# A change to a kernel

A Trainium2 kernel in raw Bass for eight cores. Each change is traced through the code before it is run; then its result is given, and at the end why.

## The inputs

From the reference program:

~~~python
D_MODEL = 1024
BATCH = 32
SEQ = 2048
DEPTH = 2
N_MIXERS = 2
N_MEM = 256
HG_HEADS = 8
HG_DK = D_MODEL // HG_HEADS
HG_DV = D_MODEL // HG_HEADS
D_MIX = HG_HEADS * HG_DV
HG_CHUNK = 16
CONV_WIDTH = 3
XA_HEADS = 4
XA_DH = 128
D_XA = XA_HEADS * XA_DH
D_IN = 4 * D_MIX + D_XA
D_CAT = D_MIX + D_XA
N_HGRN = (DEPTH + 1) // 2
N_CONV = DEPTH // 2
DN_ALPHA = (2 * DEPTH) ** 0.25
DN_BETA = (8 * DEPTH) ** -0.25
LN_EPS = 1e-5
RMS_EPS = 1e-5
kernel_name = "hgrn2_shortconv_memxattn_deepnorm_hybrid"
def setup_inputs(seed: int = 0) -> dict:
    key = jax.random.key(seed)
    ks = jax.random.split(key, 14)
    f32 = jnp.float32
    x = jax.random.normal(ks[0], (BATCH, SEQ, D_MODEL), f32)
    mem = jax.random.normal(ks[1], (BATCH, N_MEM, D_MODEL), f32)
    w_in = jax.random.normal(ks[2], (DEPTH, D_MODEL, D_IN), f32) * D_MODEL ** -0.5
    w_out = jax.random.normal(ks[3], (DEPTH, D_CAT, D_MODEL), f32) * (D_CAT ** -0.5 * DN_BETA)
    ln_g = 1.0 + 0.02 * jax.random.normal(ks[4], (DEPTH, D_MODEL), f32)
    ln_b = 0.02 * jax.random.normal(ks[5], (DEPTH, D_MODEL), f32)
    hgrn_lb_logits = 0.1 * jax.random.normal(ks[6], (N_HGRN + 1, D_MIX), f32)
    hgrn_norm_w = 1.0 + 0.02 * jax.random.normal(ks[7], (N_HGRN, HG_DV), f32)
    conv_w = jax.random.normal(ks[8], (N_CONV, CONV_WIDTH, D_MIX), f32) * CONV_WIDTH ** -0.5
    mem_ln_g = 1.0 + 0.02 * jax.random.normal(ks[9], (D_MODEL,), f32)
    mem_ln_b = 0.02 * jax.random.normal(ks[10], (D_MODEL,), f32)
    w_mem_kv = jax.random.normal(ks[11], (D_MODEL, 2 * D_XA), f32) * D_MODEL ** -0.5
    return {"x": x, "mem": mem, "w_in": w_in, "w_out": w_out, "ln_g": ln_g, "ln_b": ln_b,
            "hgrn_lb_logits": hgrn_lb_logits, "hgrn_norm_w": hgrn_norm_w, "conv_w": conv_w,
            "mem_ln_g": mem_ln_g, "mem_ln_b": mem_ln_b, "w_mem_kv": w_mem_kv}
~~~

## The kernel

This version passes the check below. Parts that the changes do not touch are left out, as marked.

~~~python
import numpy as np
from contextlib import ExitStack
import concourse.bass as bass
import concourse.mybir as mybir
from concourse.bass_utils import run_bass_kernel_spmd
F32 = mybir.dt.float32
BF16 = mybir.dt.bfloat16
AF = mybir.ActivationFunctionType
ALU = mybir.AluOpType
D = 1024
DIN = 4608
NMEM = 256
ST = 512
ALPHA = 4.0 ** 0.25
LN_EPS = 1e-5
RMS_EPS = 1e-5
XA_SCALE = 128.0 ** -0.5
NCORES = 8
RING = "ABCD"
BANKS = RING + "EFGH"
NPARTS = 9
NRES = 3
KEYS_BY_DMA = 24
PROBS_BY_DMA = 24
ROWS_BY_DMA = 2
CASTING = 24
CAT_SLOTS = {"h": 12, "x0": 5, "c": 11, "x1": 5}
class Queue:
    def __init__(self, eng):
        self.eng = eng
        self.met = {}
    def wait_ge(self, sem, value):
        if value > self.met.get(sem.name, 0):
            self.eng.wait_ge(sem, value)
            self.met[sem.name] = value
class Fills:
    def __init__(self):
        self.count = {b: 0 for b in BANKS}
        self.number = {}
        self.bank = {}
        self.turn = 0
    def next(self, bank, name):
        if bank is None:
            bank = RING[self.turn % len(RING)]
            self.turn += 1
        self.bank[name] = bank
        self.number[name] = self.count[bank]
        self.count[bank] += 1
        return bank, self.number[name]
SEMS = (
    ["full_" + b for b in BANKS] + ["drained_" + b for b in BANKS]
    + ["consts", "eps", "mhalf", "ident", "fresh", "zero", "params", "affine", "lng0", "lng1", "lbl", "lbp", "convw", "normw", "lbsig"]
    + ["mem_in0", "mem_in1", "mstat", "mvar", "mlog", "mrstd", "mneg", "mnorm", "mscale", "mtb", "ktok", "xtb0", "xtb1"]
    + [f"stage{i}" for i in range(9)] + ["recast", "bounce0", "bounce1", "wo_back0", "wo_back1"] + [f"x_raw{c}" for c in range(8)] + ["x_first0", "x_first1"]
    + [f"{n}{i}" for n in ("part", "back") for i in range(NPARTS)] + [f"wo_load{i}" for i in range(4)]
    + [f"{n}{i}" for n in ("x_res", "stored") for i in range(NRES)] + ["x_in0", "x_in1"]
    + ["lf", "en", "ed", "dgx", "rs", "rsg", "sq", "scan", "rho", "dsub", "carry", "dgd", "rho0", "ktb", "qtb", "ub", "state",
       "halo_in", "halo_out", "cv0", "cv1", "cv2", "mgate", "conv",
       "xmax", "xrec", "xp", "xpt", "lnst", "lnag", "lneps", "lnlog", "lnrstd", "lnc", "lnout", "xbb"]
)
class Kernel:
    def __init__(self, nc, es, nseq, slen):
        self.nc, self.nseq, self.slen = nc, nseq, slen
        self.nsub = slen // ST
        self.nsb = nseq * self.nsub
        self.nunits = 8 * self.nsb
        self.nsteps = self.nunits + 18
        self.sem = {n: es.enter_context(nc.semaphore(n)) for n in SEMS}
        self.fills = Fills()
        self.part_no = {}
        self.read_no = {}
        self.tile_no = {}
        self.tile_of_step = {}
        self.mtiles = 2 * nseq
        self.groups = [(0, 1)] + [(a, min(a + 2, nseq)) for a in range(1, nseq, 2)]
        for s in range(self.nsteps):
            for part in self.parts(s):
                self.part_no[part] = len(self.part_no)
            if s == PROBS_BY_DMA:
                self.by_pe_count = len(self.read_no)
            if self.memory_read(s):
                self.read_no[self.memory_read(s)] = len(self.read_no)
            if self.out_tile(s):
                self.tile_of_step[s] = len(self.tile_no)
                self.tile_no[self.out_tile(s)] = len(self.tile_no)
        self.tiles = list(self.tile_no)
        self.heads_list = list(self.read_no)
        self.part_list = list(self.part_no)
        self.cast_list = []
        begins = {}
        for s in range(self.nsteps):
            begins[s] = len(self.cast_list)
            self.cast_list += self.unit_casts(s) + self.other_casts(s)
        self.cast_no = {part: f for f, part in enumerate(self.cast_list)}
        self.stage_of, self.stage_turn, self.stage_before = [], [], []
        last, turns = {}, {}
        for f in range(len(self.cast_list)):
            if f < begins[8]:
                t = (0, 1, 5, 6, 7, 2, 3, 4)[f % 8]
            elif f < begins[15]:
                t = (0, 5, 6, 7)[f % 4]
            elif f < begins[18]:
                t = (0, 5, 6, 7, 8)[f % 5]
            else:
                t = (0, 1, 7, 8)[f % 4]
            self.stage_of.append(t)
            self.stage_before.append(last.get(t))
            turns[t] = turns.get(t, 0) + 1
            self.stage_turn.append(turns[t])
            last[t] = f
        self.stage_last = last
        self.bounce_after = max(f for f in range(begins[8]) if self.stage_of[f] == 1) + 1
        self.loads_of, self.backs_of = {}, {}
        loads, backs = [0] * NPARTS, [0] * NPARTS
        for part, n in self.part_no.items():
            r = n % NPARTS
            if part not in self.cast_no:
                loads[r] += 1
                self.loads_of[part] = loads[r]
            elif self.goes_back(part):
                backs[r] += 1
                self.backs_of[part] = backs[r]
        self.wo_loads, self.wo_fresh = {}, {}
        loads, layer = 0, 0
        for l, sb, tt in self.tiles:
            if tt == 0:
                self.wo_fresh[l, sb] = l != layer
                loads, layer = loads + (l != layer), l
                self.wo_loads[l, sb] = loads
    def has_unit(self, u):
        return 0 <= u < self.nunits
    def memory_read(self, s):
        it, j = divmod(s, 8)
        l, sb, h = (1, it - 2, j) if j < 4 else (0, it, j - 4)
        return (l, sb, h) if 0 <= sb < self.nsb else None
    def out_tile(self, s):
        it, j = divmod(s, 8)
        l, sb, tt = (1, it - 3, j + 2) if j < 2 else (0, it - 1, j - 2) if j < 6 else (1, it - 2, j - 6)
        return (l, sb, tt) if 0 <= sb < self.nsb else None
    def is_short(self, s):
        return self.has_unit(s) and not self.out_tile(s)
    def memory_parts(self, s):
        if 2 <= s <= 5:
            return [("k", 0, s - 2), ("w", 0, s - 2)]
        if 11 <= s <= 14 and self.nseq > 1:
            return [("k", 1, s - 11), ("w", 1, s - 11)]
        return []
    def part_groups(self, part):
        return range(1, len(self.groups)) if part[1] else (0,)
    def rows_by_pe(self, s):
        tile = self.out_tile(s - 1)
        return tile[1:] if tile and tile[0] == 0 and tile[1] < ROWS_BY_DMA else None
    def group_of(self, sq):
        return (sq + 1) // 2
    def memory_rows(self, s, after=0):
        s -= after
        if s == 0:
            return 1
        if 3 <= s and s - 1 < self.mtiles:
            return s - 1
        return None
    def memory_columns(self, n):
        return self.memT[0][:, :, n * 128:(n + 1) * 128] if n < 2 else self.memT[1][:, :, (n - 2) * 128:(n - 1) * 128]
    def group_columns(self, g):
        a, b = self.groups[g]
        return self.memT[0] if g == 0 else self.memT[1][:, :, (a - 1) * 256:(b - 1) * 256]
    def out_pieces(self, s):
        if 1 <= s < 5:
            return [("o", 0, s - 1)]
        if 5 <= s < 9:
            return [("o", 0, 2 * s - 6), ("o", 0, 2 * s - 5)]
        if 10 <= s < 18:
            n = s - 10
            return [("o", 1, i) for i in range((3 * n + 1) // 2, (3 * n + 4) // 2)]
        return []
    def unit_parts(self, s):
        return [(0, s, a) for a in (1, 0, 3, 2)] if self.has_unit(s) else []
    def other_parts(self, s):
        out = []
        if self.memory_read(s):
            l, sb, h = self.memory_read(s)
            out += [(l, 8 * sb + h, 4)]
        out += self.memory_parts(s)
        if self.has_unit(s - 14):
            out += [(1, s - 14, a) for a in (0, 1, 2, 3)]
        return out
    def parts(self, s):
        return self.unit_parts(s) + self.other_parts(s)
    def is_cast(self, part):
        if part[0] in ("k", "w"):
            return part[1] == 0
        return part[1] < (8 if part[0] else 16)
    def goes_back(self, part):
        return self.is_cast(part) and (part[0] != 0 or part[1] >= 8)
    def home(self, part):
        if part[0] in ("k", "w"):
            return (part[0], 0, part[2])
        return part[0], part[1] % 8 + (0 if part[0] else 8), part[2]
    def unit_casts(self, s):
        return [part for part in self.unit_parts(s) if self.is_cast(part)]
    def other_casts(self, s):
        return self.out_pieces(s) + [part for part in self.other_parts(s) if self.is_cast(part)]
    def ready(self, part):
        if part in self.cast_no:
            return self.sem["recast"], self.cast_no[part] + 1
        return self.sem[f"part{self.part_no[part] % NPARTS}"], 16 * self.loads_of[part]
    def written_back(self, part):
        return self.sem[f"back{self.part_no[part] % NPARTS}"], 16 * self.backs_of[part]
    def full(self, *name):
        f = self.fills
        return self.sem["full_" + f.bank[name]], f.number[name] + 1
    def drained(self, *name):
        f = self.fills
        return self.sem["drained_" + f.bank[name]], f.number[name] + 1
    def drain(self, *name):
        return self.sem["drained_" + self.fills.bank[name]]
    def psum(self, *name):
        return self.bank[self.fills.bank[name]]
    def cat(self, kind, n):
        return self.cats[kind][:, n % CAT_SLOTS[kind], :]
    def sb(self, es, name, shape, dt):
        return es.enter_context(self.nc.sbuf_tensor(name, list(shape), dt))
    def ps(self, es, name, shape, dt):
        return es.enter_context(self.nc.psum_tensor(name, list(shape), dt))
def io_tensors(k):
    nc, nt = k.nc, k.nseq * k.slen
    k.x_d = nc.dram_tensor("x", [nt, D], F32, kind="ExternalInput").ap()
    k.xt_d = nc.dram_tensor("xt", [8, 128, nt], F32, kind="ExternalInput").ap()
    k.mem_d = nc.dram_tensor("mem", [k.nseq * NMEM, D], F32, kind="ExternalInput").ap()
    k.win_d = nc.dram_tensor("w_in", [2, 36, 128, D], F32, kind="ExternalInput").ap()
    k.wout_d = nc.dram_tensor("w_out", [2, 12, 128, D], F32, kind="ExternalInput").ap()
    k.lng_d = nc.dram_tensor("ln_g", [2, D], F32, kind="ExternalInput").ap()
    k.lnb_d = nc.dram_tensor("ln_b", [2, D], F32, kind="ExternalInput").ap()
    k.lbl_d = nc.dram_tensor("hgrn_lb_logits", [128, 2, 8], F32, kind="ExternalInput").ap()
    k.nw_d = nc.dram_tensor("hgrn_norm_w", [128, 1], F32, kind="ExternalInput").ap()
    k.cw_d = nc.dram_tensor("conv_w", [128, 3, 8], F32, kind="ExternalInput").ap()
    k.mg_d = nc.dram_tensor("mem_ln_g", [1, D], F32, kind="ExternalInput").ap()
    k.mb_d = nc.dram_tensor("mem_ln_b", [1, D], F32, kind="ExternalInput").ap()
    k.wkv_d = nc.dram_tensor("w_mem_kv", [8, 128, D], F32, kind="ExternalInput").ap()
    k.y_d = nc.dram_tensor("y", [nt, D], F32, kind="ExternalOutput").ap()
    k.winB = nc.dram_tensor("winB", [2, 36, 128, D], BF16, kind="Internal").ap()
    k.woutB = nc.dram_tensor("woutB", [2, 12, 128, D], BF16, kind="Internal").ap()
    k.wkvB = nc.dram_tensor("wkvB", [8, 128, D], BF16, kind="Internal").ap()
    k.x1_d = nc.dram_tensor("x1", [nt, D], F32, kind="Internal").ap()
def weight_rows(part):
    if part[0] == "o":
        return part
    if part[0] in ("k", "w"):
        return "kv", 0, part[2] + (4 if part[0] == "w" else 0)
    l, u, a = part
    return "in", l, 32 + u % 8 if a == 4 else 4 * (u % 8) + a
def weights_f32(k, part):
    kind, l, row = weight_rows(part)
    return k.wout_d[l, row, :, :] if kind == "o" else k.wkv_d[row, :, :] if kind == "kv" else k.win_d[l, row, :, :]
def weights_bf16(k, part):
    kind, l, row = weight_rows(part)
    return k.woutB[l, row, :, :] if kind == "o" else k.wkvB[row, :, :] if kind == "kv" else k.winB[l, row, :, :]
def tiles(k, es):
    k.ident = k.sb(es, "ident", [128, 128], BF16)
    k.ones = k.sb(es, "ones", [128, 128], BF16)
    k.cmask = k.sb(es, "cmask", [128, 128], F32)
    k.lng = [k.sb(es, f"lng{l}", [128, D], F32) for l in range(2)]
    k.lnb = [k.sb(es, f"lnb{l}", [128, D], F32) for l in range(2)]
    k.KT = k.sb(es, "KT", [128, 4, k.nseq * 256], BF16)
    k.VV = k.sb(es, "VV", [128, 2 * k.nseq, 512], BF16)
    k.lbl = k.sb(es, "lbl", [128, 2, 8], F32)
    k.lbp = k.sb(es, "lbp", [128, 3, 8], F32)
    k.convw = k.sb(es, "convw", [128, 3, 8], F32)
    k.normw = k.sb(es, "normw", [128, 1], F32)
    k.mhalf = k.sb(es, "mhalf", [128, 1], F32)
    k.lneps = k.sb(es, "lneps", [128, 1], F32)
    k.rmseps = k.sb(es, "rmseps", [128, 1], F32)
    k.mstat = k.sb(es, "mstat", [128, 2, 6], F32)
    k.mmv = k.sb(es, "mmv", [128, 4], F32)
    k.wp = [k.sb(es, f"wp{i}", [128, 8, 128], BF16) for i in range(NPARTS)]
    k.xTa = [k.sb(es, f"xTa{i}", [128, 8, ST], BF16) for i in range(2)]
    k.W = [k.sb(es, f"W{h}", [128, 128], F32) for h in range(8)]
    k.bcar = k.sb(es, "bcar", [128, 8], F32)
    k.rho = k.sb(es, "rho", [128, 8, 5], F32)
    k.dg = [k.sb(es, f"dg{i}", [128, 8], F32) for i in range(2)]
    k.halo = k.sb(es, "halo", [128, 8, 2], F32)
    k.lnst = [k.sb(es, f"lnst{i}", [128, 2, 6], F32) for i in range(2)]
    k.lnmv = [k.sb(es, f"lnmv{i}", [128, 6], F32) for i in range(2)]
    k.wo = k.sb(es, "wo", [128, 2, 12, ST], BF16)
    k.xTb = [k.sb(es, f"xTb{i}", [128, 8, ST], BF16) for i in range(2)]
    k.xbb = [k.sb(es, f"xbb{i}", [128, D], BF16) for i in range(2)]
    k.xres = [k.sb(es, f"xres{i}", [128, D], F32) for i in range(NRES)]
    k.cats = {n: k.sb(es, "cat_" + n, [128, CAT_SLOTS[n], ST], BF16) for n in ("h", "x0")}
    late = k.sb(es, "cat_late", [128, CAT_SLOTS["c"] + CAT_SLOTS["x1"], ST], BF16)
    k.cats["c"], k.cats["x1"] = late[:, 0:CAT_SLOTS["c"], :], late[:, CAT_SLOTS["c"]:, :]
    k.stg = k.sb(es, "stg", [128, D], F32)
    k.bounce = [k.lnb[1][:, i * 512:(i + 1) * 512].bitcast(BF16) for i in range(2)]
    k.stage = [k.lng[1][:], k.lnb[1][:]] + [t[:] for t in k.xres]
    k.stage += [k.xTb[1][:, 4 * i:4 * i + 4, :].rearrange("p a f -> p (a f)").bitcast(F32) for i in range(2)] + [k.stg[:]]
    k.stage += [late[:, 7:11, :].rearrange("p a f -> p (a f)").bitcast(F32)]
    k.thf = k.sb(es, "thf", [128, ST], F32)
    k.qf = k.sb(es, "qf", [128, ST], F32)
    k.lf = k.sb(es, "lf", [128, ST], F32)
    k.Dt = k.sb(es, "Dt", [128, ST], F32)
    k.En = k.sb(es, "En", [128, ST], F32)
    k.rs = k.En
    k.gf = [k.sb(es, f"gf{i}", [128, ST], F32) for i in range(2)]
    k.vb = [k.sb(es, f"vb{i}", [128, ST], BF16) for i in range(2)]
    k.qtb = [k.sb(es, f"qtb{i}", [128, ST], BF16) for i in range(2)]
    k.ktb = k.sb(es, "ktb", [128, ST], BF16)
    k.ktok = k.sb(es, "ktok", [128, ST], BF16)
    k.Ab = k.sb(es, "Ab", [128, ST], BF16)
    k.Ub = k.sb(es, "Ub", [128, ST], BF16)
    k.sqb = k.sb(es, "sqb", [128, ST], BF16)
    k.zab = k.sb(es, "zab", [128, 2 * ST], F32)
    k.zaf, k.bcp = k.zab[:, 0:ST], k.zab[:, ST:2 * ST]
    k.ub = k.sb(es, "ub", [128, ST + 2], F32)
    k.sgcv = k.sb(es, "sgcv", [128, 2 * ST], F32)
    k.sg, k.cv = k.sgcv[:, 0:ST], k.sgcv[:, ST:2 * ST]
    k.mlg, k.mlb = k.zab[:, :], k.sgcv[:, :]
    k.mtb = k.ub[:, 0:ST].bitcast(BF16)
    k.memT = [k.xTb[0][:, 0:4, :].rearrange("p a f -> p (a f)").rearrange("p (k f) -> p k f", k=8),
              late[:, 0:12, :].rearrange("p a f -> p (a f)").rearrange("p (k f) -> p k f", k=8)]
    k.mt = [late[:, 12:16, :].rearrange("p a f -> p (a f)").bitcast(F32), k.xTb[0][:, 4:8, :].rearrange("p a f -> p (a f)").bitcast(F32)]
    k.qx = k.sb(es, "qx", [128, ST], BF16)
    k.nmx = k.sb(es, "nmx", [128, 4], F32)
    k.den = k.sb(es, "den", [128, 4], F32)
    k.rden = k.sb(es, "rden", [128, 4], F32)
    k.E = k.sb(es, "E", [128, 4, 256], F32)
    k.P = k.sb(es, "P", [128, 4, 256], BF16)
    k.PT = k.sb(es, "PT", [128, 4, 2, 128], BF16)
    k.xraw = [t[:] for t in (k.thf, k.qf, k.lf, k.Dt, k.En, k.gf[0], k.gf[1])] + [k.E[:, 2:4, :].rearrange("p a m -> p (a m)")]
    k.bank = {b: k.ps(es, "pb" + b, [128, ST], F32) for b in BANKS}
def projection(k, part):
    if part[0] in ("k", "w"):
        return part[0] * 2, part[1] * (k.nseq // 2), part[2]
    l, u, a = part
    if a == 4:
        return ("xq", l, u // 8, u % 8)
    return (("zq", "zf", "v", "zg"), ("za", "zb", "zc", "zs"))[l][a], u
def tensor_program(k, pe):
    T, S, F = k.nc.tensor, k.sem, k.fills
    def open_bank(b, *name):
        b, n = F.next(b, name)
        pe.wait_ge(S["drained_" + b], n)
        return k.bank[b], S["full_" + b]
    def weights(part):
        pe.wait_ge(*k.ready(part))
        return k.wp[k.part_no[part] % NPARTS]
    def project(part, xT):
        p, full = open_bank(None, *projection(k, part))
        wp = weights(part)
        for kc in range(8):
            if part == (0, 0, 1):
                pe.wait_ge(S[f"x_first{kc % 2}"], kc // 2 + 1)
            mm = T.matmul(p[:], lhsT=wp[:, kc, :], rhs=xT[:, kc, :], start=(kc == 0), stop=(kc == 7))
        mm.then_inc(full, 1)
    def project_rows(part, xT):
        p, full = open_bank(None, *projection(k, part))
        wp = weights(part)
        for c in range(4):
            cs = slice(c * 128, (c + 1) * 128)
            for kc in range(8):
                mm = T.matmul(p[:, cs], lhsT=xT[:, kc, cs], rhs=wp[:, kc, :], start=(kc == 0), stop=(kc == 7))
        mm.then_inc(full, 1)
    def memory_transposes(n):
        p, full = open_bank("E", "mt", n)
        pe.wait_ge(S["ident"], 1)
        pe.wait_ge(S["mtb"], n + 1)
        pb = p[:].bitcast(BF16).rearrange("p (k t) -> p k t", k=8)
        for kc in range(8):
            mm = T.transpose(out=pb[:, kc, :], in_=k.mtb[:, kc * 128:(kc + 1) * 128], identity=k.ident[:])
        mm.then_inc(full, 1)
    def memory_keys(part):
        wp = weights(part)
        for g in k.part_groups(part):
            cols = k.group_columns(g)
            n = cols.shape[2]
            p, full = open_bank(None, "kk", g, part[2])
            pe.wait_ge(*k.drained("mt", 2 * k.groups[g][1] - 1))
            for kc in range(8):
                mm = T.matmul(p[:, 0:n], lhsT=wp[:, kc, :], rhs=cols[:, kc, :], start=(kc == 0), stop=(kc == 7))
            mm.then_inc(full, 1)
    def memory_values(part):
        wp = weights(part)
        for g in k.part_groups(part):
            cols = k.group_columns(g)
            p, full = open_bank(None, "ww", g, part[2])
            pe.wait_ge(*k.drained("mt", 2 * k.groups[g][1] - 1))
            for mc in range(cols.shape[2] // 128):
                cs = slice(mc * 128, (mc + 1) * 128)
                for kc in range(8):
                    mm = T.matmul(p[:, cs], lhsT=cols[:, kc, cs], rhs=wp[:, kc, :], start=(kc == 0), stop=(kc == 7))
            mm.then_inc(full, 1)
    def unit_scores(u):
        pe.wait_ge(S["ktb"], u + 1)
        if u < KEYS_BY_DMA:
            p, full = open_bank("E", "kt", u)
            pb = p[:].bitcast(BF16)
            for c in range(4):
                cs = slice(c * 128, (c + 1) * 128)
                mm = T.transpose(out=pb[:, cs], in_=k.ktb[:, cs], identity=k.ident[:])
            mm.then_inc(full, 1)
# ... lines 399 to 404 left out
    def unit_state(u):
        p, full = open_bank("G", "ds", u)
        if u < KEYS_BY_DMA:
            pe.wait_ge(*k.drained("kt", u))
        else:
            pe.wait_ge(S["ktok"], 16 * (u - KEYS_BY_DMA + 1))
        pe.wait_ge(*k.drained("v", u))
        for c in range(4):
            cs = slice(c * 128, (c + 1) * 128)
            mm = T.matmul(p[:, cs], lhsT=k.ktok[:, cs], rhs=k.vb[u % 2][:, cs], start=True, stop=True)
        mm.then_inc(full, 1)
    def unit_out(u):
        p, full = open_bank("H", "o", u)
        pe.wait_ge(*k.drained("sc", u))
        pe.wait_ge(S["ub"], 4 * u + 4)
        for c in range(4):
            cs = slice(c * 128, (c + 1) * 128)
            T.matmul(p[:, cs], lhsT=k.vb[u % 2][:, cs], rhs=k.Ab[:, cs], start=True, stop=False)
            mm = T.matmul(p[:, cs], lhsT=k.Ub[:, cs], rhs=k.qtb[u % 2][:, cs], start=False, stop=True)
        mm.then_inc(full, 1)
    def unit_square_sums(u):
        pe.wait_ge(S["zero"], 1)
        p, full = open_bank("G", "ss", u)
        pe.wait_ge(S["sq"], u + 1)
        T.matmul(p[:], lhsT=k.ones[:], rhs=k.sqb[:], start=True, stop=True).then_inc(full, 1)
    def read_scores(l, sb, h):
        pe.wait_ge(*k.drained("xq", l, sb, h))
        sq = sb // k.nsub
        pe.wait_ge(*k.drained("kk", k.group_of(sq), h))
        for half, b in enumerate("FG"):
            p, full = open_bank(b, "xs", l, sb, h, half)
            for i in range(2):
                tt = 2 * half + i
                mm = T.matmul(p[:, i * 256:(i + 1) * 256], lhsT=k.qx[:, tt * 128:(tt + 1) * 128], rhs=k.KT[:, h, sq * 256:(sq + 1) * 256], start=True, stop=True)
            mm.then_inc(full, 1)
    def read_transposes(l, sb, h):
        p, full = open_bank("E", "pt", l, sb, h)
        pe.wait_ge(S["xp"], k.read_no[l, sb, h] + 1)
        pb = p[:].bitcast(BF16).rearrange("p (b t) -> p b t", b=8)
        for b in range(8):
            mm = T.transpose(out=pb[:, b, :], in_=k.P[:, b // 2, b % 2 * 128:(b % 2 + 1) * 128], identity=k.ident[:])
        mm.then_inc(full, 1)
    def read_values(l, sb, h):
        n = k.read_no[l, sb, h]
        sq = sb // k.nsub
        p, full = open_bank("E", "xv", l, sb, h)
        pe.wait_ge(*k.drained("ww", k.group_of(sq), h))
        if n < k.by_pe_count:
            pe.wait_ge(*k.drained("pt", l, sb, h))
        else:
            pe.wait_ge(S["xpt"], 16 * (n - k.by_pe_count + 1))
        for mc in range(2):
            mm = T.matmul(p[:].rearrange("p (a t) -> p a t", a=4), lhsT=k.VV[:, 2 * sq + mc, h * 128:(h + 1) * 128], rhs=k.PT[:, :, mc, :], start=(mc == 0), stop=(mc == 1))
        mm.then_inc(full, 1)
    def out_half(l, sb, tt, half):
        p, full = open_bank(None, "y", l, sb, tt, half)
        pe.wait_ge(S["conv" if l else "drained_H"], 8 * sb + 8)
        pe.wait_ge(*k.drained("xv", l, sb, 3))
# ... lines 463 to 471 left out
    def transposes(sb, tt):
        p, full = open_bank("E", "yt", sb, tt)
        pe.wait_ge(S["xbb"], 4 * sb + tt + 1)
        pb = p[:].bitcast(BF16).rearrange("p (k t) -> p k t", k=8)
        for kc in range(8):
            mm = T.transpose(out=pb[:, kc, :], in_=k.xbb[tt % 2][:, kc * 128:(kc + 1) * 128], identity=k.ident[:])
        mm.then_inc(full, 1)
    def conv_part(v, a):
        if v % 8 == 0 and a == 0:
            if v // 8 < ROWS_BY_DMA:
                pe.wait_ge(*k.drained("yt", v // 8, 3))
            else:
                for i in range(2):
                    pe.wait_ge(S[f"xtb{i}"], 16 * 2 * (v // 8 + 1 - ROWS_BY_DMA))
        project((1, v, a), k.xTb[v // 8 % 2])
    def memory_projections(s):
        for part in k.memory_parts(s):
            if part[0] == "k":
                memory_keys(part)
            else:
                memory_values(part)
    for s in range(k.nsteps):
        it, j = divmod(s, 8)
        u, v = s, s - 14
# ... lines 496 to 550 left out
def scalar_program(k, act):
    A, S = k.nc.scalar, k.sem
# ... lines 553 to 557 left out
    def memory_rstd(n):
        act.wait_ge(S["eps"], 1)
        act.wait_ge(S["mvar"], n + 1)
        A.activation(out=k.mmv[:, 1:2], in_=k.mmv[:, 1:2], func=AF.Ln, bias=k.lneps[:, 0:1]).then_inc(S["mlog"], 1)
        act.wait_ge(S["mlog"], n + 1)
        A.activation(out=k.mmv[:, 2:3], in_=k.mmv[:, 1:2], func=AF.Exp, scale=-0.5).then_inc(S["mrstd"], 1)
    def row_rstd(l, sb, tt):
        n = k.tile_no[l, sb, tt]
        mv = k.lnmv[n % 2]
        act.wait_ge(S["lneps"], n + 1)
        A.activation(out=mv[:, 2:3], in_=mv[:, 1:2], func=AF.Ln).then_inc(S["lnlog"], 1)
        act.wait_ge(S["lnlog"], n + 1)
        A.activation(out=mv[:, 2:3], in_=mv[:, 2:3], func=AF.Exp, scale=-0.5).then_inc(S["lnrstd"], 1)
    def memory_norm(n):
        act.wait_ge(S["mneg"], n + 1)
        A.activation(out=k.mt[n % 2], in_=k.mt[n % 2], func=AF.Identity, scale=k.mmv[:, 2:3], bias=k.mmv[:, 3:4]).then_inc(S["mnorm"], 1)
    def memory_columns(n):
        act.wait_ge(*k.full("mt", n))
        pb = k.psum("mt", n)[:].bitcast(BF16).rearrange("p (k t) -> p k t", k=8)
        A.copy(out=k.memory_columns(n), in_=pb).then_inc(k.drain("mt", n), 1)
    def memory_keys(g, h):
        a, b = k.groups[g]
        act.wait_ge(*k.full("kk", g, h))
        A.copy(out=k.KT[:, h, 256 * a:256 * b], in_=k.psum("kk", g, h)[:, 0:256 * (b - a)]).then_inc(k.drain("kk", g, h), 1)
    def memory_values(g, h):
        a, b = k.groups[g]
        act.wait_ge(*k.full("ww", g, h))
        A.copy(out=k.VV[:, 2 * a:2 * b, h * 128:(h + 1) * 128], in_=k.psum("ww", g, h)[:, 0:256 * (b - a)].rearrange("p (m f) -> p m f", f=128)).then_inc(k.drain("ww", g, h), 1)
    def unit_forget(u):
        act.wait_ge(S["ktb"], u)
        act.wait_ge(*k.full("zf", u))
        A.activation(out=k.thf[:], in_=k.psum("zf", u)[:], func=AF.Tanh, scale=0.5).then_inc(k.drain("zf", u), 1)
    def unit_query(u):
        act.wait_ge(S["qtb"], u)
        act.wait_ge(*k.full("zq", u))
        A.activation(out=k.qf[:], in_=k.psum("zq", u)[:], func=AF.Silu).then_inc(k.drain("zq", u), 1)
    def unit_gate(u):
        if u >= 2:
            act.wait_ge(*k.drained("o", u - 2))
        act.wait_ge(*k.full("zg", u))
        A.activation(out=k.gf[u % 2][:], in_=k.psum("zg", u)[:], func=AF.Silu).then_inc(k.drain("zg", u), 1)
    def unit_log(u):
        h = u % 8
        act.wait_ge(S["lbp"], 3)
        act.wait_ge(S["carry"], u)
        act.wait_ge(*k.drained("zf", u))
        A.activation(out=k.lf[:], in_=k.thf[:], func=AF.Ln, scale=k.lbp[:, 0, h:h + 1], bias=k.lbp[:, 1, h:h + 1]).then_inc(S["lf"], 1)
    def unit_value(u):
        if u >= 2:
            act.wait_ge(*k.full("o", u - 2))
        act.wait_ge(*k.full("v", u))
        A.copy(out=k.vb[u % 2][:], in_=k.psum("v", u)[:]).then_inc(k.drain("v", u), 1)
    def unit_decay(u):
        dg = k.dg[u % 2]
        act.wait_ge(S["ktb"], u)
        if u >= 2:
            act.wait_ge(*k.drained("o", u - 2))
        act.wait_ge(S["dsub"], u + 1)
        A.activation(out=k.En[:], in_=k.Dt[:], func=AF.Exp, scale=-1.0).then_inc(S["en"], 1)
        act.wait_ge(S["en"], u + 1)
        A.activation(out=k.Dt[:], in_=k.Dt[:], func=AF.Exp).then_inc(S["ed"], 1)
        act.wait_ge(S["dgd"], u + 1)
        A.activation(out=dg[:, 4:8], in_=dg[:, 0:4], func=AF.Exp).then_inc(S["dgx"], 1)
    def unit_squares(u):
        if u >= 1:
            act.wait_ge(*k.full("ss", u - 1))
        act.wait_ge(*k.full("o", u))
        A.activation(out=k.sqb[:], in_=k.psum("o", u)[:], func=AF.Square).then_inc(S["sq"], 1)
    def unit_rms(u):
        if u >= 1:
            act.wait_ge(*k.drained("o", u - 1))
        act.wait_ge(*k.full("ss", u))
        act.wait_ge(S["zero"], 1)
        act.wait_ge(S["ktb"], min(u + 2, k.nunits))
        A.activation(out=k.rs[:], in_=k.psum("ss", u)[:], func=AF.Ln, scale=1.0 / 128.0, bias=k.rmseps[:, 0:1]).then_inc(k.drain("ss", u), 1)
        act.wait_ge(*k.drained("ss", u))
        A.activation(out=k.rs[:], in_=k.rs[:], func=AF.Exp, scale=-0.5).then_inc(S["rs"], 1)
    def read_query(l, sb, h):
        n = k.read_no[l, sb, h]
        if n >= 1:
            act.wait_ge(*k.full("xs", *k.heads_list[n - 1], 1))
        act.wait_ge(*k.full("xq", l, sb, h))
        A.activation(out=k.qx[:], in_=k.psum("xq", l, sb, h)[:], func=AF.Copy, scale=XA_SCALE).then_inc(k.drain("xq", l, sb, h), 1)
    def read_exp(l, sb, h):
        n = k.read_no[l, sb, h]
        act.wait_ge(S["xmax"], 2 * n + 2)
        act.wait_ge(S["xrec"], n)
        act.wait_ge(S["xp"], n)
        act.wait_ge(S["ident"], 1)
        for tt in range(4):
            name = ("xs", l, sb, h, tt // 2)
            op = A.activation(out=k.E[:, tt, :], in_=k.psum(*name)[:, tt % 2 * 256:(tt % 2 + 1) * 256], func=AF.Exp, bias=k.nmx[:, tt:tt + 1], accum_out=k.den[:, tt:tt + 1])
            if tt % 2:
                op.then_inc(k.drain(*name), 1)
    def read_probs(l, sb, h):
        n = k.read_no[l, sb, h]
        if n > k.by_pe_count:
            act.wait_ge(S["xpt"], 16 * (n - k.by_pe_count))
        elif n >= 1:
            act.wait_ge(*k.full("pt", *k.heads_list[n - 1]))
        act.wait_ge(S["xrec"], n + 1)
        for tt in range(4):
            op = A.activation(out=k.P[:, tt, :], in_=k.E[:, tt, :], func=AF.Copy, scale=k.rden[:, tt:tt + 1])
        op.then_inc(S["xp"], 1)
    def read_out(l, sb, h):
        kind, n = ("x0", "x1")[l], 4 * sb + h
        old = n - CAT_SLOTS[kind]
        if old >= 0:
            act.wait_ge(*k.full("y", l, old // 4, 3, 1))
        elif l == 1:
            act.wait_ge(*k.full("ww", len(k.groups) - 1, 3))
        act.wait_ge(*k.full("xv", l, sb, h))
        A.copy(out=k.cat(kind, n), in_=k.psum("xv", l, sb, h)[:]).then_inc(k.drain("xv", l, sb, h), 1)
    def row_cast(l, sb, tt):
        old = 4 * sb + tt - 2
        if old >= 4 * ROWS_BY_DMA:
            act.wait_ge(S[f"xtb{tt % 2}"], 16 * ((old - 4 * ROWS_BY_DMA) // 2 + 1))
        elif old >= 0:
            act.wait_ge(*k.full("yt", old // 4, old % 4))
        n = k.tile_no[l, sb, tt]
        act.wait_ge(S["lnout"], n + 1)
        A.copy(out=k.xbb[tt % 2][:], in_=k.xres[n % NRES][:]).then_inc(S["xbb"], 1)
    def conv_a(v):
        act.wait_ge(S["mtb"], k.mtiles)
        act.wait_ge(S["mgate"], v)
        act.wait_ge(*k.full("za", v))
        A.copy(out=k.zaf[:], in_=k.psum("za", v)[:]).then_inc(k.drain("za", v), 1)
    def conv_b(v):
        if v >= 1:
            act.wait_ge(*k.drained("zc", v - 1))
        act.wait_ge(*k.full("zb", v))
        A.copy(out=k.bcp[:], in_=k.psum("zb", v)[:]).then_inc(k.drain("zb", v), 1)
    def conv_gate(v):
        act.wait_ge(S["conv"], v)
        act.wait_ge(*k.full("zs", v))
        A.activation(out=k.sg[:], in_=k.psum("zs", v)[:], func=AF.Silu).then_inc(k.drain("zs", v), 1)
    def conv_tap2(v):
        c = v % 8
        act.wait_ge(S["convw"], 16)
        act.wait_ge(S["conv"], v)
        act.wait_ge(*k.drained("zc", v))
        A.activation(out=k.cv[:], in_=k.ub[:, 2:ST + 2], func=AF.Copy, scale=k.convw[:, 2, c:c + 1]).then_inc(S["cv0"], 1)
    memory_rstd(0)
    memory_norm(0)
    for s in range(k.nsteps):
        u, v = s, s - 14
        unit, read, tile = k.has_unit(u), k.memory_read(s), k.out_tile(s)
# ... lines 705 to 728 left out
        for part in k.memory_parts(s):
# ... lines 730 to 752 left out
def vector_program(k, dve):
    V, S = k.nc.vector, k.sem
# ... lines 755 to 760 left out
    def memory_stats(n):
        dve.wait_ge(S[f"mem_in{n % 2}"], 16 * (n // 2 + 1))
        dve.wait_ge(S["mnorm"], n)
        for hf in range(2):
            V.bn_stats(out=k.mstat[:, hf, :], in_=k.mt[n % 2][:, hf * 512:(hf + 1) * 512]).then_inc(S["mstat"], 1)
        dve.wait_ge(S["mstat"], 2 * n + 2)
        V.bn_aggr(out=k.mmv[:, 0:2], in_=k.mstat[:].rearrange("p a b -> p (a b)")).then_inc(S["mvar"], 1)
    def memory_shift(n):
        dve.wait_ge(S["mrstd"], n + 1)
        V.scalar_tensor_tensor(out=k.mmv[:, 3:4], in0=k.mmv[:, 0:1], scalar=-1.0, in1=k.mmv[:, 2:3], op0=ALU.mult, op1=ALU.mult).then_inc(S["mneg"], 1)
    def memory_affine(n):
        mt = k.mt[n % 2]
        dve.wait_ge(S["mnorm"], n + 1)
        dve.wait_ge(S["affine"], 32)
        V.tensor_tensor(out=mt, in0=mt, in1=k.mlg, op=ALU.mult).then_inc(S["mscale"], 1)
        dve.wait_ge(S["mscale"], n + 1)
        if n >= 1:
            dve.wait_ge(*k.full("mt", n - 1))
        V.tensor_tensor(out=k.mtb, in0=mt, in1=k.mlb, op=ALU.add).then_inc(S["mtb"], 1)
# ... lines 780 to 783 left out
    V.tensor_scalar(out=k.lbp[:, 1, :], in0=k.lbp[:, 0, :], scalar1=-1.0, scalar2=1.0, op0=ALU.mult, op1=ALU.add).then_inc(S["lbp"], 1)
    V.tensor_scalar(out=k.lbp[:, 2, :], in0=k.lbp[:, 0, :], scalar1=-1.0, scalar2=None, op0=ALU.mult).then_inc(S["lbp"], 1)
    memory_shift(0)
    memory_affine(0)
    dve.wait_ge(S["consts"], 1)
    dve.wait_ge(S["fresh"], 1)
    def begins(u):
        return u // 8 % k.nsub == 0
    def closes(u):
        return u // 8 % k.nsub == k.nsub - 1
    def feature_major(sb, tt):
        if sb == 0:
            dve.wait_ge(*k.full("ww", 0, 3))
            dve.wait_ge(S["mtb"], k.mtiles)
        else:
            for t in (5, 6):
                dve.wait_ge(S["recast"], k.stage_last[t] + 1)
        dve.wait_ge(*k.full("yt", sb, tt))
        pb = k.psum("yt", sb, tt)[:].bitcast(BF16).rearrange("p (k t) -> p k t", k=8)
        V.tensor_copy(k.xTb[sb][:, :, tt * 128:(tt + 1) * 128], pb).then_inc(k.drain("yt", sb, tt), 1)
    def unit_scores(u):
        if u < KEYS_BY_DMA:
            if u >= 1:
                dve.wait_ge(*k.full("ds", u - 1))
            dve.wait_ge(*k.full("kt", u))
            V.tensor_copy(k.ktok[:], k.psum("kt", u)[:].bitcast(BF16)[:, 0:ST]).then_inc(k.drain("kt", u), 1)
        if u >= 1:
            dve.wait_ge(*k.full("o", u - 1))
        dve.wait_ge(*k.full("sc", u))
        dve.wait_ge(S["ident"], 1)
        V.tensor_tensor(out=k.Ab[:].rearrange("p (c t) -> p c t", c=4), in0=k.psum("sc", u)[:].rearrange("p (c t) -> p c t", c=4),
                        in1=k.cmask[:].unsqueeze(1).to_broadcast([128, 4, 128]), op=ALU.mult).then_inc(k.drain("sc", u), 1)
    def unit_state(u):
        dg, W, ds = k.dg[u % 2], k.W[u % 8], k.psum("ds", u)
        dve.wait_ge(S["dgx"], u + 1)
        for c in range(4):
# ... lines 820 to 822 left out
            elif u >= 8:
                dve.wait_ge(*k.drained("ds", u - 8))
            V.tensor_scalar(out=k.Ub[:, cs], in0=W[:], scalar1=dg[:, 4 + c:5 + c], scalar2=None, op0=ALU.mult).then_inc(S["ub"], 1)
            dve.wait_ge(*k.full("ds", u))
            if c == 3 and closes(u):
# ... lines 828 to 864 left out
    def unit_out(u):
        dve.wait_ge(S["rs"], u + 1)
        dve.wait_ge(*k.drained("zg", u))
        V.tensor_tensor(out=k.rs[:], in0=k.rs[:], in1=k.gf[u % 2][:], op=ALU.mult).then_inc(S["rsg"], 1)
        dve.wait_ge(S["rsg"], u + 1)
        dve.wait_ge(S["normw"], 16)
        old = u - CAT_SLOTS["h"]
        if old >= 0:
            dve.wait_ge(*k.full("y", 0, old // 8, 3, 1))
        dve.wait_ge(S["sq"], u + 1)
        V.scalar_tensor_tensor(out=k.cat("h", u), in0=k.psum("o", u)[:], scalar=k.normw[:, 0:1], in1=k.rs[:], op0=ALU.mult, op1=ALU.mult).then_inc(k.drain("o", u), 1)
    def memory_done():
        dve.wait_ge(*k.full("ww", len(k.groups) - 1, 3))
    def read_max(l, sb, h):
        n = k.read_no[l, sb, h]
        if n >= 1:
            dve.wait_ge(*k.drained("xs", *k.heads_list[n - 1], 1))
        for half in range(2):
            name = ("xs", l, sb, h, half)
            dve.wait_ge(*k.full(*name))
            V.tensor_reduce(out=k.nmx[:, 2 * half:2 * half + 2], in_=k.psum(*name)[:].rearrange("p (t m) -> p t m", t=2), axis=mybir.AxisListType.X, op=ALU.max, negate=True).then_inc(S["xmax"], 1)
    def read_reciprocal(l, sb, h):
        n = k.read_no[l, sb, h]
        dve.wait_ge(S["xp"], n)
        dve.wait_ge(*k.drained("xs", l, sb, h, 1))
        V.reciprocal(out=k.rden[:], in_=k.den[:]).then_inc(S["xrec"], 1)
    def read_columns(l, sb, h):
        n = k.read_no[l, sb, h]
        if n >= 1:
            dve.wait_ge(*k.full("xv", *k.heads_list[n - 1]))
        dve.wait_ge(*k.full("pt", l, sb, h))
        V.tensor_copy(k.PT[:].rearrange("p a b t -> p (a b t)"), k.psum("pt", l, sb, h)[:].bitcast(BF16)).then_inc(k.drain("pt", l, sb, h), 1)
    def residual(l, sb, tt):
# ... lines 898 to 908 left out
        dve.wait_ge(S["lnag"], n + 1)
        V.tensor_scalar(out=mv[:, 1:2], in0=mv[:, 1:2], scalar1=LN_EPS, scalar2=None, op0=ALU.add).then_inc(S["lneps"], 1)
    def normalise(l, sb, tt):
        n = k.tile_no[l, sb, tt]
        xr, mv = k.xres[n % NRES], k.lnmv[n % 2]
        dve.wait_ge(S[f"lng{l}"], 32)
        V.scalar_tensor_tensor(out=xr[:], in0=xr[:], scalar=mv[:, 0:1], in1=k.lng[l][:], op0=ALU.subtract, op1=ALU.mult).then_inc(S["lnc"], 1)
        dve.wait_ge(S["lnc"], n + 1)
        dve.wait_ge(S["lnrstd"], n + 1)
        V.scalar_tensor_tensor(out=xr[:], in0=xr[:], scalar=mv[:, 2:3], in1=k.lnb[l][:], op0=ALU.mult, op1=ALU.add).then_inc(S["lnout"], 1)
    def conv_product(v):
        dve.wait_ge(S["cv0"], v)
        dve.wait_ge(S["halo_out"], v)
        dve.wait_ge(S["halo_in"], v + 1)
        dve.wait_ge(*k.drained("zb", v))
        dve.wait_ge(*k.full("zc", v))
        V.tensor_tensor(out=k.ub[:, 2:ST + 2], in0=k.psum("zc", v)[:], in1=k.bcp[:], op=ALU.mult).then_inc(k.drain("zc", v), 1)
    def conv_taps(v):
        c = v % 8
        dve.wait_ge(*k.drained("zc", v))
        dve.wait_ge(S["cv0"], v + 1)
        V.scalar_tensor_tensor(out=k.cv[:], in0=k.ub[:, 1:ST + 1], scalar=k.convw[:, 1, c:c + 1], in1=k.cv[:], op0=ALU.mult, op1=ALU.add).then_inc(S["cv1"], 1)
        dve.wait_ge(S["cv1"], v + 1)
        V.scalar_tensor_tensor(out=k.cv[:], in0=k.ub[:, 0:ST], scalar=k.convw[:, 0, c:c + 1], in1=k.cv[:], op0=ALU.mult, op1=ALU.add).then_inc(S["cv2"], 1)
    def conv_out(v):
        dve.wait_ge(S["cv2"], v + 1)
        dve.wait_ge(S["mgate"], v + 1)
        old = v - CAT_SLOTS["c"]
        if old >= 0:
            dve.wait_ge(*k.full("y", 1, old // 8, 3, 1))
        else:
            memory_done()
            if v >= 7:
                dve.wait_ge(S["recast"], k.stage_last[8] + 1)
        V.tensor_tensor(out=k.cat("c", v), in0=k.sg[:], in1=k.cv[:], op=ALU.mult).then_inc(S["conv"], 1)
    for s in range(k.nsteps):
        it, j = divmod(s, 8)
        u, v = s, s - 14
# ... lines 947 to 983 left out
def pool_program(k, pool):
    P, S = k.nc.gpsimd, k.sem
    def load_x(sb):
        if sb >= 2:
            pool.wait_ge(*k.full("v", 8 * (sb - 2) + 7))
            pool.wait_ge(*k.full("xq", 0, sb - 2, 3))
        P.dma_start(out=k.xTa[sb % 2][:], in_=k.xt_d[:, :, sb * ST:(sb + 1) * ST].rearrange("k p t -> p k t")).then_inc(S[f"x_in{sb % 2}"], 16)
    def rstd(tile):
        n = k.tile_no[tile]
        mv = k.lnmv[n % 2]
        pool.wait_ge(S["mhalf"], 1)
        pool.wait_ge(S["lneps"], n + 1)
        P.tensor_tensor(out=mv[:, 2:3], in0=mv[:, 1:2], in1=k.mhalf[:], op=ALU.pow).then_inc(S["lnrstd"], 1)
    def halo_in(v):
        pool.wait_ge(*k.full("mt", k.mtiles - 1))
        pool.wait_ge(S["cv2"], v)
        if v // 8 % k.nsub == 0:
            P.memset(k.ub[:, 0:2], 0.0).then_inc(S["halo_in"], 1)
        else:
            pool.wait_ge(S["halo_out"], v - 7)
            P.tensor_copy(k.ub[:, 0:2], k.halo[:, v % 8, :]).then_inc(S["halo_in"], 1)
    def halo_out(v):
        pool.wait_ge(*k.drained("zc", v))
        pool.wait_ge(S["halo_in"], v + 1)
        P.tensor_copy(k.halo[:, v % 8, :], k.ub[:, ST:ST + 2]).then_inc(S["halo_out"], 1)
    def gate(v):
        pool.wait_ge(*k.drained("za", v))
        pool.wait_ge(*k.drained("zs", v))
        P.tensor_tensor(out=k.sg[:], in0=k.zaf[:], in1=k.sg[:], op=ALU.mult).then_inc(S["mgate"], 1)
# ... lines 1013 to 1035 left out
    for part in first[:2]:
# ... lines 1037 to 1041 left out
    for part in first[2:]:
# ... lines 1043 to 1049 left out
    P.tensor_copy(k.ident[:], tmpf).then_inc(S["ident"], 1)
    for s in range(k.nsteps):
        it, j = divmod(s, 8)
        v = s - 14
# ... lines 1054 to 1057 left out
        for part in k.other_casts(s):
            cast(part)
        if j == (3 if it else 4) and it + 1 < k.nsb:
            load_x(it + 1)
        for part in k.unit_casts(s + 1):
# ... lines 1063 to 1067 left out
def sync_program(k, sp):
    Y, S = k.nc.sync, k.sem
    done = {"casts": 0}
    def stage(part):
        f = k.cast_no[part]
        t = k.stage_of[f]
        if k.stage_before[f] is not None:
            write_back(k.stage_before[f])
            sp.wait_ge(S["recast"], k.stage_before[f] + 1)
# ... lines 1077 to 1083 left out
    def write_back(upto):
        for f in range(done["casts"], upto):
            part = k.cast_list[f]
            if part[:2] == ("o", 1):
                sp.wait_ge(S["recast"], f + 1)
                Y.dma_start(out=weights_bf16(k, part), in_=k.bounce[part[2] % 2]).then_inc(S[f"bounce{part[2] % 2}"], 16)
            elif part[0] != "o" and k.goes_back(part):
                sp.wait_ge(S["recast"], f + 1)
                n = k.part_no[part]
                Y.dma_start(out=weights_bf16(k, part), in_=k.wp[n % NPARTS][:].rearrange("p k j -> p (k j)")).then_inc(S[f"back{n % NPARTS}"], 16)
        done["casts"] = max(upto, done["casts"])
    def load_part(part):
        n = k.part_no[part]
        sp.wait_ge(*k.written_back(k.home(part)))
        old = k.part_list[n - NPARTS]
        sp.wait_ge(*k.full(*projection(k, old)))
        if k.goes_back(old):
            sp.wait_ge(*k.written_back(old))
        Y.dma_start(out=k.wp[n % NPARTS][:].rearrange("p k j -> p (k j)"), in_=weights_bf16(k, part)).then_inc(S[f"part{n % NPARTS}"], 16)
    def write_back_out(half, g):
        rows = slice(6 * half + 3 * g, 6 * half + 3 * g + 3)
        sp.wait_ge(S["recast"], k.cast_no["o", 0, 6 * half + 5] + 1)
        Y.dma_start(out=k.woutB[0, rows, :, :].rearrange("q p f -> p q f"), in_=k.wo[:, half, 6 * g:6 * g + 6, :].rearrange("p (q k) f -> p q (k f)", q=3)).then_inc(S[f"wo_back{half}"], 16)
    def load_out(l, sb, half):
        sp.wait_ge(*k.full("y", *k.tiles[k.tile_no[l, sb, 0] - 1], half))
        sp.wait_ge(S[f"wo_back{half}"], 32)
        for i in range(2):
            sp.wait_ge(S[f"bounce{i}"], 16 * 6)
        for g in range(2):
            rows = slice(6 * half + 3 * g, 6 * half + 3 * g + 3)
            Y.dma_start(out=k.wo[:, half, 6 * g:6 * g + 6, :].rearrange("p (q k) f -> p q (k f)", q=3), in_=k.woutB[l, rows, :, :].rearrange("q p f -> p q f")).then_inc(S[f"wo_load{half * 2 + g}"], 16)
# ... lines 1115 to 1128 left out
    def store_rows(l, sb, tt):
        n = k.tile_no[l, sb, tt]
        rows = slice(sb * ST + tt * 128, sb * ST + (tt + 1) * 128)
        sp.wait_ge(S["lnout"], n + 1)
        Y.dma_start(out=(k.y_d if l else k.x1_d)[rows, :], in_=k.xres[n % NRES][:]).then_inc(S[f"stored{n % NRES}"], 16)
    def load_memory(n):
        if n >= 2:
            sp.wait_ge(S["mtb"], n - 1)
        Y.dma_start(out=k.mt[n % 2], in_=k.mem_d[n * 128:(n + 1) * 128, :]).then_inc(S[f"mem_in{n % 2}"], 16)
    def transpose_keys(u):
        sp.wait_ge(S["ktb"], u + 1)
        sp.wait_ge(*k.full("ds", u - 1))
        Y.dma_start_transpose(out=k.ktok[:].rearrange("p (c f) -> p c f", c=4), in_=k.ktb[:]).then_inc(S["ktok"], 16)
    def transpose_probs(l, sb, h):
        n = k.read_no[l, sb, h]
        sp.wait_ge(S["xp"], n + 1)
        sp.wait_ge(*k.full("xv", *k.heads_list[n - 1]))
        Y.dma_start_transpose(out=k.PT[:].rearrange("p a b t -> p (a b) t"), in_=k.P[:].rearrange("p a m -> p (a m)")).then_inc(S["xpt"], 16)
    def transpose_rows(sb, tt):
        sp.wait_ge(*k.full("zs", 8 * sb - 9))
        sp.wait_ge(*k.full("xq", 1, sb - 2, 3))
        sp.wait_ge(S["xbb"], 4 * sb + tt + 1)
        Y.dma_start_transpose(out=k.xTb[sb % 2][:, :, tt * 128:(tt + 1) * 128], in_=k.xbb[tt % 2][:]).then_inc(S[f"xtb{tt % 2}"], 16)
    def load_norm(l):
        Y.dma_start(out=k.lng[l][:], in_=k.lng_d[l:l + 1, :].partition_broadcast(128)).then_inc(S[f"lng{l}"], 16)
        Y.dma_start(out=k.lnb[l][:], in_=k.lnb_d[l:l + 1, :].partition_broadcast(128)).then_inc(S[f"lng{l}"], 16)
    def load_affine():
        Y.dma_start(out=k.mlg, in_=k.mg_d[0:1, :].partition_broadcast(128)).then_inc(S["affine"], 16)
        Y.dma_start(out=k.mlb, in_=k.mb_d[0:1, :].partition_broadcast(128)).then_inc(S["affine"], 16)
# ... lines 1158 to 1164 left out
    for part in k.unit_casts(0)[1:]:
        stage(part)
    load_affine()
    for s in range(k.nsteps + 2):
        tile = k.out_tile(s)
        reload = tile and tile[2] == 0 and k.wo_fresh[tile[0], tile[1]]
        if s > 0 and k.memory_rows(s, 1):
            load_memory(k.memory_rows(s, 1))
        for part in k.unit_parts(s):
            if not k.is_cast(part):
                load_part(part)
            elif s > 0:
# ... lines 1177 to 1179 left out
        for part in k.other_casts(s):
            stage(part)
        if k.other_casts(s - 1) or k.unit_casts(s):
            write_back(k.cast_no[(k.unit_casts(s) or k.other_casts(s - 1))[-1]] + 1)
        before = k.out_tile(s - 2)
        if before and before[0] == 0 and ROWS_BY_DMA <= before[1] and before[2] < 3:
            transpose_rows(*before[1:])
        loads = [part for part in k.other_parts(s) if not k.is_cast(part)]
        if k.memory_read(s):
            for part in loads[:1]:
# ... lines 1190 to 1195 left out
        for part in loads[:min(2, max(0, len(loads) - 1))]:
# ... lines 1197 to 1199 left out
        for part in loads[2:max(2, len(loads) - 1)]:
# ... lines 1201 to 1203 left out
        for part in loads[-1:]:
            load_part(part)
        before = k.out_tile(s - 1)
# ... lines 1207 to 1235 left out
_NC_CACHE = {}
def _layout_w_in(w):
    wk = w.reshape(2, 8, 128, DIN)
    mix = wk[..., :4096].reshape(2, 8, 128, 4, 8, 128).transpose(0, 4, 3, 2, 1, 5).reshape(2, 32, 128, D)
    xa = wk[..., 4096:].reshape(2, 8, 128, 4, 128).transpose(0, 3, 2, 1, 4).reshape(2, 4, 128, D)
    return np.ascontiguousarray(np.concatenate([mix, xa], axis=1))
def _layout_w_out(w):
    wk = w.reshape(2, 6, 2, 128, 2, ST).transpose(0, 4, 1, 3, 2, 5)
    return np.ascontiguousarray(wk.reshape(2, 12, 128, D))
def _layout_w_kv(w):
    return np.ascontiguousarray(w.reshape(8, 128, 8, 128).transpose(2, 1, 0, 3).reshape(8, 128, D))
def _columns(v):
    return np.ascontiguousarray(v.reshape(-1, 8, 128).transpose(2, 0, 1))
# ... lines 1249 to 1280 left out
~~~

## The check

Each version is built for the chip and then run in the instruction-level simulator with its race detector on. The run must end, and the outputs must be finite and agree with the reference within bounds. A version can fail by a data race, a semaphore race, a deadlock, NaN or inf, wrong values, a read of memory that it has not written, or a refusal by the build. The simulator fills memory that was never written with NaN and refuses most reads of bytes that still belong to an earlier tile. The race detector takes semaphore waits and drains, with what follows from them, as order. Queue order serves between TensorE's matmuls and transposes, except in the row-tile case below; on another engine it does not order a compute instruction's write after an earlier compute instruction's read, whatever the distance. It also counts as data races, when nothing orders them, two engines on one PSUM bank and 32-partition quadrant, reads included; two matmuls from different row tiles of one tiling mode into one bank and quadrant; and two Pool instructions in which different Q7 cores both read or both write the same 16 partitions, the cores being counted from each operand's start partition. A wait on an engine's compute instruction covers its earlier compute instructions. Most reads of SBUF or PSUM bytes last written under another tensor's name are refused, padding included.

## Change 1, to the kernel above

~~~diff
--- before.py
+++ after.py
@@ -64,7 +64,7 @@
         self.nsub = slen // ST
         self.nsb = nseq * self.nsub
         self.nunits = 8 * self.nsb
-        self.nsteps = self.nunits + 18
+        self.nsteps = self.nunits + 19
         self.sem = {n: es.enter_context(nc.semaphore(n)) for n in SEMS}
         self.fills = Fills()
         self.part_no = {}
@@ -135,6 +135,11 @@
         return (l, sb, h) if 0 <= sb < self.nsb else None
     def out_tile(self, s):
         it, j = divmod(s, 8)
+        late = self.nunits + 14
+        if s in (late - 5, late):
+            return (1, self.nsb - 2, 3) if s == late else None
+        if s > late:
+            return (1, self.nsb - 1, s - late - 1) if s < late + 5 else None
         l, sb, tt = (1, it - 3, j + 2) if j < 2 else (0, it - 1, j - 2) if j < 6 else (1, it - 2, j - 6)
         return (l, sb, tt) if 0 <= sb < self.nsb else None
     def is_short(self, s):
~~~

### Trace

1. Hunk one: `self.nsteps = self.nunits + 19`, one more trip in each engine's step loop. Hunk two: `out_tile` gains `late = self.nunits + 14`. Step `late - 5` returns None, step `late` returns `(1, self.nsb - 2, 3)`, and steps `late + 1` to `late + 4` return the four tiles of the last block. It touches tile numbering, the "y" fills in ring banks A to D, `xres`, `wo`, and every wait on `full("y", ...)`.

2. Sizes: 32 batches over 8 cores give nseq 4 and slen 2048. Hence nsub is 4, nsb 16 and nunits 128. nsteps goes from 146 to 147, and `late` is 142.

3. Mapping by hand. At s = 136, it = 17 and j = 0 give (1,14,2), unchanged. At s = 137 the old result was (1,14,3) and the new one is None. At s = 138 to 141 the branch j < 6 gives (0,16,...), which is None because sb = 16 is out of range. s = 142 now gives (1,14,3) where (1,15,0) stood. s = 143 to 146 give (1,15,0) to (1,15,3).

4. Is a tile lost or doubled? No: s = 146 is the last trip of `range(147)`. The sync loop runs to 148, where `s < late + 5` is false and None is returned. Tile order is the same, so `tile_no` and the `n % NRES` slots keep their values. Early steps fall through to the old expression.

5. Do other step predicates shift? `memory_read(s)` depends only on s, and sb = 16 at s = 144 and beyond gives None. `unit_parts` ends at 127. `other_parts` emits (1, s - 14, a) up to s = 141, where v = 127. `is_short` needs a unit, so s is below 128. `rows_by_pe` concerns layer 0 only. These stay put.

6. Which readers rely on tile (1,14,3) being early? First `conv_out`: `old = v - CAT_SLOTS["c"]`, then `dve.wait_ge(*k.full("y", 1, old // 8, 3, 1))`. With 11 slots, v = 122 gives old 111 and block 13. v = 123 gives old 112 and block 14, hence the wait is on the second half of (1,14,3). v = 123 belongs to step 137, exactly where that tile used to sit. Now TensorE issues it in step 142.

7. Does that wait block anything the tile needs? The tile's own `out_half` waits on `S["conv"]` at 8 * 14 + 8 = 120, which `conv_out(119)` meets, so not directly. The path through PSUM has to be followed. `conv_gate(124)` does `act.wait_ge(S["conv"], 124)`, and the 124th increment is `conv_out(123)`. Only `conv_gate(124)` drains zs(124).

8. TensorE takes ring banks in turn, with `open_bank(None, ...)` waiting for all earlier fills of the bank to be drained. zs(124) is projected for step 138. After it come za, zb, zc and zs for v = 125, 126 and 127, plus the xq projection for step 139: at least twelve fills before the tile of step 142. Within four fills the turn returns to the bank of zs(124), and TensorE waits for a drain that `conv_gate(124)` has not given.

9. Closing the loop: tile (1,14,3) is behind that bank wait in TensorE's program; `conv_out(123)` waits for the tile; `conv_gate(124)` waits for `conv_out(123)`; the bank waits for `conv_gate(124)`. Part of the step loops is left out, but a lag of a step would not lift the tile above the projections of v = 125 to 127.

10. A second cycle of the same kind exists in `read_out`. `CAT_SLOTS["x1"]` is 5, so n = 60 gives old 55, block 13, while n = 61 gives old 56, block 14: `act.wait_ge(*k.full("y", l, old // 4, 3, 1))` names (1,14,3) again. This is read (1,15,1) of step 137. ScalarE stops there, and xv(1,15,1) in bank E is not drained, nor are the following conv fills in the ring. The reads (1,15,2) and (1,15,3) on TensorE need bank E before step 142, so this blocks too.

11. Other places, briefly. The slot reuse itself stays guarded by those same waits, so no overwrite of a `cats` slot slips through. `store_rows` and `xres` indices follow `tile_no`. The names looked up by `full` exist, because the tile is still issued on TensorE. The bodies of `out_half`, `residual` and `load_rows` are partly left out and are not needed for the finding.

12. Weighing: the cycles of steps 9 and 10 depend on no timing, since each link is a printed wait and in-order issue. No race, stale read or wrong value is seen before them. The forecast is that progress stops around steps 137 to 139, with TensorE, ScalarE and VectorE waiting on one another.

Verdict before the run: it deadlocks (chance of passing: 2 in 100).

### Result

The version deadlocked.

~~~text
DeadlockException: Deadlock detected!
simulate(): machine quiescent with 5 timeline(s) still parked — deadlock:
  Core 0: ACT waits for DVE, DVE waits for PE, PE waits for ACT.
  Core 0: ACT is stuck at I-30459 (EventSemaphore, just before kernel.py:654): xmax (Sem222) is 252 and must be >= 254. DVE I-40448 (TensorReduce, kernel.py:890) would add 1, but comes 3 instructions after I-40445, where DVE is stuck; 3 more instructions would add to it.
  Core 0: DVE is stuck at I-40445 (EventSemaphore, just before kernel.py:948): full_D (Sem103) is 352 and must be >= 356. PE I-23306 (Matmult, kernel.py:356) would add 1, but comes 40 instructions after I-23266, where PE is stuck; 5 more instructions would add to it.
  Core 0: PE is stuck at I-23266 (EventSemaphore, just before kernel.py:356): drained_B (Sem109) is 351 and must be >= 352. ACT I-30467 (TensorCopy, kernel.py:689) would add 1, but comes 8 instructions after I-30459, where ACT is stuck; 6 more instructions would add to it.
  Core 0: PL is stuck at I-42429 (EventSemaphore, just before kernel.py:1013): drained_D (Sem111) is 351 and must be >= 352. ACT I-30498 (TensorCopy, kernel.py:694) would add 1, but comes 39 instructions after I-30459, where ACT is stuck; 6 more instructions would add to it.
  Core 0: SP is stuck at I-46414 (EventSemaphore, just before kernel.py:1151): xp (Sem224) is 126 and must be >= 127. ACT I-30478 (Activation, kernel.py:665) would add 1, but comes 19 instructions after I-30459, where ACT is stuck; 1 more instruction would add to it.
~~~

## Trying a fix

Steps 6 to 9 found it: DVE's missing full_D 356 is half 1 of (1,14,3), awaited by conv_out(123), behind drained_B 352 on PE. ACT's xmax 254 belongs to read 126, another branch. Step 10's x1 wait needs the same cure: separate slots for the last five c and three x1.

~~~diff
--- before.py
+++ after.py
@@ -222,5 +222,9 @@
     def psum(self, *name):
         return self.bank[self.fills.bank[name]]
+    def spare(self, kind, n):
+        return (kind == "c" and n >= self.nunits - 5) or (kind == "x1" and n >= 4 * self.nsb - 3)
     def cat(self, kind, n):
+        if self.spare(kind, n):
+            kind = {"c": "h", "x1": "x0"}[kind]
         return self.cats[kind][:, n % CAT_SLOTS[kind], :]
     def sb(self, es, name, shape, dt):
@@ -668,5 +672,7 @@
         kind, n = ("x0", "x1")[l], 4 * sb + h
         old = n - CAT_SLOTS[kind]
-        if old >= 0:
+        if k.spare(kind, n):
+            act.wait_ge(*k.full("y", 0, k.nsb - 1, 3, 1))
+        elif old >= 0:
             act.wait_ge(*k.full("y", l, old // 4, 3, 1))
         elif l == 1:
@@ -940,5 +946,7 @@
         dve.wait_ge(S["mgate"], v + 1)
         old = v - CAT_SLOTS["c"]
-        if old >= 0:
+        if k.spare("c", v):
+            dve.wait_ge(*k.full("y", 0, k.nsb - 1, 3, 1))
+        elif old >= 0:
             dve.wait_ge(*k.full("y", 1, old // 8, 3, 1))
         else:
~~~

Values 123 to 127 take h slots 3 to 7, and reads 61 to 63 take x0 slots 1 to 3. Both wait for tile (0,15,3) of step 133, so neither needs step 142, and block 14 stays intact. No SBUF is added. The main risk is the left-out body of out_half: it likely fetches through cat, but direct indexing would read old columns. The left-out step loops are a smaller risk. Chance of passing: 80 in 100.

The patched version passed the check.

The run confirms that the program ends with correct values and no reported race; it was not run on a chip. The patch cures the fault: layer-0 storage already read replaces the slots of block 14, and every moved tile stays where the change put it. In the cause, "another branch" is false: ACT's xmax wait is a link of the reported cycle. The `read_max` of read 126 that it awaits comes after `conv_out(123)` on DVE, and the drain of bank B that PE awaits comes after the `read_exp` of read 126 on ACT. That `out_half` reads through `cat` was a guess at left-out lines. The c and x1 halves were not tested apart.

## Why change 1 failed

The deciding rule comes from the code: each engine meets its waits in program order, so a wait must not stand ahead of work that the awaited tile needs first. Before the change the tile was issued in step 137, ahead of the later projections, and the same waits were met. The Trainium skill's "Debugging Trainium Hangs" page lists unsatisfiable semaphore waits as a cause of hangs, so a chip would likely hang too; not run.

The trace in hindsight. The forecast of a deadlock was right, by the right cause. Step 10 is false in "ScalarE stops there", said of `read_out` for (1,15,1): ScalarE stands at the `read_exp` wait of read 126, (1,15,2). Steps 8 and 9 choose the undrained zs(124) as the TensorE link; the reported link is the TensorCopy drain of za(124) from bank B, in `conv_a`, held behind `read_exp`. Their zs chain is another blockage in the code, not the one met first. Step 12's range of steps 137 to 139 holds, since read 126 belongs to step 138. The patched version passes with the tile still in step 142, which bears out step 6 in taking the slot-reuse wait as the place to look.

To carry over. When an output tile is issued later while its readers stay put, find every slot-reuse wait that names the tile, then check whether its issuing engine must first get through ring-bank fills whose drains depend on that same waiter.
